# A change to a kernel

A Trainium2 kernel in raw Bass. Each change is traced through the code before it is run; then its result is given, and at the end why.

## The inputs

From the reference program:

~~~python
D_MODEL = 1024
BATCH = 1
SEQ = 1024
DEPTH = 1
MIX_WIDTH = D_MODEL
HEAD_DIM = 64
ATT_WIDTH = MIX_WIDTH // 2
ATT_HEADS = ATT_WIDTH // HEAD_DIM
IDX_HEADS = 4
IDX_DIM = HEAD_DIM
TOPK_MAX = 256
Q_BLOCK = 128
ROPE_THETA = 10000.0
INDEXER_SCALE = (IDX_HEADS ** -0.5) * (IDX_DIM ** -0.5)
SSD_WIDTH = MIX_WIDTH - ATT_WIDTH
SSD_HEAD_DIM = 64
SSD_HEADS = SSD_WIDTH // SSD_HEAD_DIM
SSD_GROUPS = 2
D_STATE = 64
CONV_WIDTH = 4
CONV_CH = SSD_WIDTH + 2 * SSD_GROUPS * D_STATE
CHUNK = 128
N_GROUPS_MOE = 4
EXPERTS_PER_GROUP = 4
N_EXPERTS = N_GROUPS_MOE * EXPERTS_PER_GROUP
TOP_K_IN_GROUP = 2
EXPERT_FF = 256
ALPHA = (2 * DEPTH) ** 0.25
BETA = (8 * DEPTH) ** -0.25
LN_EPS = 1e-5
IN_SPLIT_SIZES = (ATT_WIDTH, HEAD_DIM, HEAD_DIM, IDX_HEADS * IDX_DIM, IDX_DIM, IDX_HEADS, SSD_WIDTH, CONV_CH, SSD_HEADS)
IN_WIDTH = sum(IN_SPLIT_SIZES)
IN_SPLIT_POINTS = tuple(int(v) for v in np.cumsum(IN_SPLIT_SIZES)[:-1])
DEPTH_2 = 2
GRID_W = 64
NA_WIN_H = 8
NA_WIN_W = 16
def setup_inputs(seed=0):
    out = dict(first_inputs(seed))
    for name, value in second_inputs(seed + 1).items():
        if name != "x":
            out[name + "_2"] = value
    return out
def setup_inputs(seed=0):
    import zlib
    import numpy as np
    out = dict(_drawn_inputs(seed))
    spreads = {}
    factors = {'b_route_group': 5.802, 'b_route_expert': 5.144, 'swa_sink_2': 8.0, 'mla_q_norm_2': 2.681}
    for name, (base, spread) in spreads.items():
        noise = np.random.default_rng([zlib.crc32(name.encode()), seed]).standard_normal(out[name].shape)
        drawn = base * np.exp(spread * noise) if base else spread * noise
        out[name] = jnp.asarray(drawn.astype(out[name].dtype))
    for name, factor in factors.items():
        out[name] = (out[name] * factor).astype(out[name].dtype)
    return out
~~~

## The kernel

This version passes the check below. Parts that the changes do not touch are left out, as marked.

~~~python
from contextlib import ExitStack
import numpy as np
import concourse.bass as bass
from concourse import mybir
# ... lines 5 to 10 stand in the diff
P = 128
S = 1024
D = 1024
T = S // P
KD = D // P
HALF = 512
BANK = 512
HEADS = 8
HD = 64
IDX_HEADS = 4
INDEXER_SCALE = (IDX_HEADS ** -0.5) * (HD ** -0.5)
TOPK = 256
SSD_HEADS = 8
STATE = 64
CONV = 4
EXPERTS = 16
FF = 256
ALPHA = 2.0 ** 0.25
LN_EPS = 1e-5
ROWS_Z = 512
V0, IW0, DT0 = 0, 64, 68
SMALL = 76
ROPE_CHUNKS = 8
XBC_CHUNKS = 6
LAYERS = 2
RMS_EPS = 1e-6
GRID_W = 64
GRID_H = S // GRID_W
NA_HEADS = 4
NA_H = 8
# ... lines 41 to 43 left out
OTHER_CHUNKS = (0, 1, 2, 3, 6)
# ... lines 45 to 49 left out
BLOCKS = (2 * S - EXPERTS) // P + EXPERTS
RAW_SLOTS = 3
class Book:
    def __init__(self, nc):
        self.nc = nc
        self.before = None
        self.count = 0
class Stage:
# ... lines 58 to 61 left out
    def __enter__(self):
        book = self.book
        nc = book.nc
        book.count += 1
        self.own = ExitStack()
        self.sems = [self.own.enter_context(nc.semaphore(f"{n}_{book.count}")) for n in self.names]
        self.opened = ExitStack()
        block = self.opened.enter_context(nc.Block(no_gpsimd_drain=False))
        old = book.before.sems if book.before else []
        @block.sync
        def _(sp):
            for s in old:
                sp.sem_clear(s)
            for to, what in self.meanwhile:
                sp.dma_start(to, what).then_inc(self.sems[-1], 16)
        self.block = block
        return (block, *(self.sems[:-1] if self.meanwhile else self.sems))
    def __exit__(self, kind, value, trace):
        if kind is not None:
# ... lines 81 to 88 left out
        self.book.before = self
        return False
class Chain:
    def __init__(self, eng, sem):
        self.eng, self.sem, self.n = eng, sem, 0
    def step(self, ins):
        ins.then_inc(self.sem, 1)
        self.n += 1
        self.eng.wait_ge(self.sem, self.n)
def tile(t, size=P):
    return slice(t * size, (t + 1) * size)
def spread(ap, shape):
    return ap.unsqueeze(len(shape) - 1).broadcast_to(shape)
def turn(book, ps, ident, rows, turned, width, gain=None, meanwhile=()):
    nc = book.nc
    chunks = width // P
    groups = [(c, h) for c in range(chunks) for h in range(2)]
    with Stage(book, "turned_full", "read_by_act", "read_by_dve", meanwhile=meanwhile) as (block, full, by_act, by_dve):
        @block.tensor
        def _(pe):
            for g, (c, h) in enumerate(groups):
# ... lines 110 to 119 left out
        def _(act):
            for g, (c, h) in enumerate(groups):
                if g % 2 == 0:
                    act.wait_ge(full, g + 1)
                    out = turned[:, c, tile(h, HALF)]
                    if gain is None:
                        nc.scalar.activation(out, ps[:, g % 8, :], ACT.Copy).then_inc(by_act, 1)
                    else:
                        nc.scalar.activation(out, ps[:, g % 8, :], ACT.Copy, scale=gain[:, c:c + 1]).then_inc(by_act, 1)
        @block.vector
        def _(dve):
            for g, (c, h) in enumerate(groups):
                if g % 2 == 1:
                    dve.wait_ge(full, g + 1)
                    out = turned[:, c, tile(h, HALF)]
                    if gain is None:
# ... lines 136 to 139 left out
def root_mean_squares(book, rows, segments, eps, stats, junk, source=None, meanwhile=()):
# ... lines 141 to 144 left out
    with Stage(book, "rows_in0", "rows_in1", "rows_in2", "rows_in3", "squares", "means", "roots", "dve_steps",
               meanwhile=meanwhile) as (block, rows_in0, rows_in1, rows_in2, rows_in3, squares, means, roots, steps):
        rows_in = [rows_in0, rows_in1, rows_in2, rows_in3]
        if source is not None:
# ... lines 149 to 153 left out
        def _(act):
            for t in range(T):
                if source is not None:
                    act.wait_ge(rows_in[t // 2], 16)
                for j, (a, b) in enumerate(segments):
                    if t * n + j >= 2:
                        act.wait_ge(squares, t * n + j - 1)
                    nc.scalar.activation(junk[:, (t * n + j) % 2, 0:b - a], rows[:, t, a:b], ACT.Square,
                                         accum_out=ss[:, t, j:j + 1]).then_inc(squares, 1)
# ... lines 163 to 166 left out
        def _(dve):
            chain = Chain(dve, steps)
            dve.wait_ge(squares, T * n)
            for j, (a, b) in enumerate(segments):
                ins = nc.vector.tensor_scalar(ss[:, :, j], ss[:, :, j], 1.0 / (b - a), eps, ALU.mult, ALU.add)
                if j == n - 1:
                    ins.then_inc(means, 1)
                else:
                    chain.step(ins)
            dve.wait_ge(roots, 1)
            chain.step(nc.vector.reciprocal(root, root))
            for t in range(T):
                for j, (a, b) in enumerate(segments):
                    nc.vector.tensor_scalar(rows[:, t, a:b], rows[:, t, a:b], root[:, t, j:j + 1], None, ALU.mult)
def turn_split(book, ps, ident, rows, high, low, width, gain=None):
    nc = book.nc
    groups = [(c, h) for c in range(width // P) for h in range(2)]
    with Stage(book, "turned_full", "high_ready", "low_ready") as (block, full, high_ready, low_ready):
        @block.tensor
        def _(pe):
            for g, (c, h) in enumerate(groups):
                if g >= 8:
                    pe.wait_ge(low_ready, g - 7)
# ... lines 190 to 193 left out
        def _(act):
            for g, (c, h) in enumerate(groups):
                act.wait_ge(full, g + 1)
                out = high[:, c, tile(h, HALF)]
                if gain is None:
                    nc.scalar.activation(out, ps[:, g % 8, :], ACT.Copy).then_inc(high_ready, 1)
                else:
                    nc.scalar.activation(out, ps[:, g % 8, :], ACT.Copy, scale=gain[:, c:c + 1]).then_inc(high_ready, 1)
        @block.vector
        def _(dve):
            for g, (c, h) in enumerate(groups):
# ... lines 205 to 207 left out
                if gain is None:
                    nc.vector.tensor_tensor(out, ps[:, g % 8, :], top, ALU.subtract).then_inc(low_ready, 1)
                else:
                    nc.vector.scalar_tensor_tensor(out=out, in0=ps[:, g % 8, :], scalar=gain[:, c:c + 1], in1=top,
                                                   op0=ALU.mult, op1=ALU.subtract).then_inc(low_ready, 1)
# ... lines 213 to 219 left out
def rotate(book, ps, turner, cos, sin, raw, chunks, parts=P):
    nc = book.nc
    order, chunks = chunks, len(chunks)
# ... lines 223 to 255 left out
def attend_pairs(book, ps, ident, pairs, scale, widest, tables=None):
    nc = book.nc
    N = len(pairs)
    halves = [(pair["keys"] + BANK - 1) // BANK for pair in pairs]
    half_first = [sum(halves[:p]) for p in range(N)]
    chunks = [pair["keys"] // P for pair in pairs]
    groups = [(2 * n + 3) // 4 for n in chunks]
# ... lines 263 to 271 left out
    with ExitStack() as ctx, Stage(
# ... lines 273 to 276 left out
        sb = lambda name, shape: ctx.enter_context(nc.sbuf_tensor(f"{name}{book.count}", shape, F32))
# ... lines 278 to 286 left out
        over = sb("over", [P, 2, 2])
# ... lines 288 to 297 left out
        def _(pe):
            def score(p):
# ... lines 300 to 349 left out
        def _(act):
            def exponentials(p):
# ... lines 352 to 357 left out
                for i in range(2):
                    nc.scalar.activation(probs[:, p % 2, i, 0:pair["keys"]], logits[:, p % 2, i, 0:pair["keys"]], ACT.Exp,
                                         scale=scale, bias=less[:, p % 4, i:i + 1],
                                         accum_out=total[:, p % 4, i:i + 1]).then_inc(probs_ready, 1)
# ... lines 362 to 386 left out
        def _(dve):
            chain = Chain(dve, steps)
            def maxima(p):
# ... lines 390 to 394 left out
                for h in range(halves[p]):
                    u, cols = half_first[p] + h, columns(p, h)
                    dve.wait_ge(scores_full, u + 1)
                    for i in range(2):
                        ins = nc.vector.tensor_tensor_reduce(
# ... lines 400 to 406 left out
                if pair["sink"] is not None:
                    chain.step(nc.vector.scalar_tensor_tensor(out=m, in0=m, scalar=scale, in1=pair["sink"], op0=ALU.mult,
                                                              op1=ALU.max))
                    if p >= 4:
                        dve.wait_ge(sink_done, sum(1 for x in pairs[:p - 3] if x["sink"] is not None))
                    nc.vector.tensor_tensor(rest[:, p % 4, :], pair["sink"], m, ALU.subtract)
                    nc.vector.tensor_scalar(less[:, p % 4, :], m, -1.0, None, ALU.mult).then_inc(logits_ready, 1)
                else:
                    nc.vector.tensor_scalar(less[:, p % 4, :], m, -scale, None, ALU.mult).then_inc(logits_ready, 1)
            def write(p):
# ... lines 417 to 420 left out
                if pair["sink"] is not None:
                    dve.wait_ge(sink_done, sum(1 for x in pairs[:p + 1] if x["sink"] is not None))
# ... lines 423 to 426 left out
                nc.vector.tensor_tensor(pair["out"].rearrange("p (h d) -> p h d", d=HD),
                                        ps[:, 7, tile(p % 2)].rearrange("p (h d) -> p h d", d=HD),
                                        spread(over[:, p % 2, :], [P, 2, HD]), ALU.mult).then_inc(written, 1)
# ... lines 430 to 456 left out
def attend_latent(book, ps, ident, q, k, v, mix, scale, meanwhile):
    nc = book.nc
    H, PAIRS = MLA_HEADS, MLA_HEADS // 2
    N = T * H
    with ExitStack() as ctx, Stage(
            book, "scores_full", "logits_ready", "probs_ready", "turned_full", "act_copied", "dve_copied",
            "values_full", "pairs_copied", "back_full", "written", "dve_steps", meanwhile=meanwhile) as (
            block, scores_full, logits_ready, probs_ready, turned_full, act_copied, dve_copied, values_full,
            pairs_copied, back_full, written, steps):
        sb = lambda name, shape: ctx.enter_context(nc.sbuf_tensor(f"{name}{book.count}", shape, F32))
# ... lines 467 to 472 left out
        over = sb("over", [P, 2, 2])
        @block.tensor
        def _(pe):
            def score(n):
# ... lines 477 to 499 left out
            score(0)
            score(1)
            for n in range(N):
# ... lines 503 to 511 left out
                if n + 2 < N:
                    score(n + 2)
# ... lines 514 to 520 left out
        def _(act):
            def exponentials(n):
# ... lines 523 to 529 left out
                nc.scalar.activation(probs[:, n % 2, :], source, ACT.Exp, scale=scale, bias=less[:, n % 4:n % 4 + 1],
                                     accum_out=total[:, p % 4, i:i + 1]).then_inc(probs_ready, 1)
            def copy_pair(p):
# ... lines 533 to 535 left out
                nc.scalar.activation(pair_out[:, p % 2, :], ps[:, 6, tile(p % 2)], ACT.Copy).then_inc(pairs_copied, 1)
            exponentials(0)
            exponentials(1)
            for n in range(N):
# ... lines 540 to 542 left out
                nc.scalar.activation(turned[:, n % 4, 0:HALF], ps[:, 4, :], ACT.Copy).then_inc(act_copied, 1)
# ... lines 544 to 549 left out
        def _(dve):
            chain = Chain(dve, steps)
            def maxima(n):
                for b in range(2):
                    dve.wait_ge(scores_full, 2 * n + b + 1)
                    ins = nc.vector.tensor_reduce(top[:, n % 2, b:b + 1], ps[:, 2 * (n % 2) + b, :], AX.X, ALU.max)
                chain.step(ins)
                if n >= 4:
                    dve.wait_ge(probs_ready, n - 3)
                nc.vector.tensor_scalar(less[:, n % 4:n % 4 + 1], top[:, n % 2, 0:1], top[:, n % 2, 1:2], -scale, ALU.max,
                                        ALU.mult).then_inc(logits_ready, 1)
            def write(p):
# ... lines 562 to 565 left out
                chain.step(nc.vector.reciprocal(over[:, p % 2, :], total[:, p % 4, :]))
                dve.wait_ge(back_full, p + 1)
                nc.vector.tensor_tensor(mix[:, t, 256 + j * P:256 + (j + 1) * P].rearrange("p (h d) -> p h d", d=HD),
                                        ps[:, 7, tile(p % 2)].rearrange("p (h d) -> p h d", d=HD),
                                        spread(over[:, p % 2, :], [P, 2, HD]), ALU.mult).then_inc(written, 1)
# ... lines 571 to 582 left out
def project_index(book, ps, A, xt, raw, small):
    nc = book.nc
    with ExitStack() as ctx, Stage(book, "x_in0", "x_in1", "w_in", "w_rows_in", "full", "read") as (
# ... lines 586 to 615 left out
                last.then_inc(full, 1)
                g += 1
        @block.scalar
        def _(act):
            g = 0
            for h in range(2):
                for chunk in INDEX_CHUNKS:
                    act.wait_ge(full, g + 1)
                    nc.scalar.activation(raw[:, chunk, tile(h, HALF)], ps[:, g, :], ACT.Copy).then_inc(read, 1)
                    g += 1
            for t in range(T):
                act.wait_ge(full, g + 1)
                nc.scalar.activation(small[:, t, :], ps[:, g % 8, 0:SMALL], ACT.Copy).then_inc(read, 1)
                g += 1
def choose_keys(book, ps, A, xt, raw, small, xbc, z, masks, moff):
    nc = book.nc
    chunks = [raw[:, c, :] for c in OTHER_CHUNKS] + [xbc[:, c, CONV - 1:] for c in range(XBC_CHUNKS)]
    M = len(chunks)
    pieces = [(0, 3), (3, 7), (7, M)]
    piece_of = [n for n, (a, b) in enumerate(pieces) for _ in range(a, b)]
    groups = [(m, h) for m in range(M) for h in range(2)] + [(None, t) for t in range(T)]
    order = []
    done = 0
    for t in range(2, T):
        order.append(("scores", t))
        if t >= 3:
            order.append(("project", done))
            done += 1
# ... lines 644 to 652 stand in the diff
        wz = wt[:, 0:4, :, :].rearrange("p m k c -> p (m k c)").rearrange("p (k w) -> p k w", w=ROWS_Z)
        causal = sb("causal", [P, P])
        iw = sb("iw", [P, T, IDX_HEADS])
        relu = sb("relu", [P, 4, S])
        sign = sb("sign", [P, NT])
        less_wanted = sb("less_wanted", [P, NT])
        found = sb("found", [P, NT])
# ... lines 660 to 665 stand in the diff
            for n, (a, b) in enumerate(pieces):
                sp.dma_start(wt[:, a:b], A["w_turned"][:, a:b]).then_inc(w_in[n], 16)
            sp.wait_ge(projected, 8)
            sp.dma_start(wz, A["w_rows_z"]).then_inc(w_z_in, 16)
        @block.gpsimd
        def _(pool):
            nc.gpsimd.memset(xbc[:, :, 0:CONV - 1], 0.0).then_inc(edge_zero, 1)
        @block.tensor
        def _(pe):
            n = 0
            for what, i in order:
                if what == "project":
                    m, part = groups[i]
                    if i >= 4:
                        pe.wait_ge(kept, i - 3)
                    if m is None:
                        pe.wait_ge(w_z_in, 16)
                    else:
                        pe.wait_ge(w_in[piece_of[m]], 16)
                    for k in range(KD):
                        if m is None:
                            lhs, rhs = xt[:, k, tile(part)], wz[:, k, :]
                        else:
                            lhs, rhs = wt[:, m, k, :], xt[:, k, tile(part, HALF)]
                        last = nc.tensor.matmul(ps[:, 4 + i % 4, :], lhs, rhs, start=(k == 0), stop=(k == KD - 1))
                    last.then_inc(projected, 1)
                    continue
                keys = (i + 1) * P
                for h in range(IDX_HEADS):
                    half = slice((h % 2) * HD, (h % 2 + 1) * HD)
                    if n >= 2:
                        pe.wait_ge(positive, n - 1)
                    for b in range((keys + BANK - 1) // BANK):
                        lo, hi = b * BANK, min((b + 1) * BANK, keys)
                        last = nc.tensor.matmul(ps[:, 2 * (n % 2) + b, 0:hi - lo], raw[half, 4 + h // 2, tile(i)],
# ... lines 701 to 715 stand in the diff
                    act.wait_ge(full, n + 1)
                    if n >= 4:
                        act.wait_ge(scored, n - 3)
# ... lines 719 to 724 stand in the diff
            chain.step(nc.vector.tensor_scalar(iw[:, :, :], small[:, :, IW0:IW0 + IDX_HEADS], INDEXER_SCALE, None,
                                               ALU.mult))
            dve.wait_ge(causal_in, 16)
            for t in range(2):
                mask = masks[:, moff[t]:moff[t] + (t + 1) * P]
# ... lines 730 to 736 stand in the diff
                for h in range(IDX_HEADS):
                    dve.wait_ge(positive, n + 1)
                    if h == 0:
                        ins = nc.vector.tensor_scalar(sc, relu[:, n % 4, 0:keys], iw[:, t, h:h + 1], None, ALU.mult)
                    else:
                        ins = nc.vector.scalar_tensor_tensor(out=sc, in0=relu[:, n % 4, 0:keys],
                                                             scalar=iw[:, t, h:h + 1], in1=sc, op0=ALU.mult,
                                                             op1=ALU.add)
                    ins.then_inc(scored, 1)
                    n += 1
                    dve.wait_ge(scored, n)
# ... lines 748 to 763 stand in the diff
                ins = nc.vector.tensor_scalar(col(less_wanted, n), col(sign, n), float(width - 2 * TOPK + 1),
                                              -float(width - TOPK + 1), ALU.mult, ALU.add)
# ... lines 766 to 786 stand in the diff
                nc.vector.tensor_scalar(equal, sc, col(bound, n), None, ALU.is_equal)
                chain.step(nc.vector.tensor_scalar(above, sc, col(bound, n), -float(TOPK), ALU.is_gt, ALU.add,
                                                   accum_out=col(found, n)))
                chain.step(nc.vector.tensor_scalar(col(found, n), col(found, n), -1.0, None, ALU.mult))
                chain.step(nc.vector.tensor_tensor_scan(place, equal, equal, 0.0, ALU.add, ALU.max))
                chain.step(nc.vector.scalar_tensor_tensor(out=equal, in0=place, scalar=col(found, n), in1=equal,
                                                          op0=ALU.is_le, op1=ALU.mult))
                chain.step(nc.vector.tensor_tensor(above, above, equal, ALU.add))
                chain.step(nc.vector.tensor_scalar(sc, above, 0.0, HIDE, ALU.is_equal, ALU.mult))
def convolve(book, A, xbc, mixed, z):
    nc = book.nc
    with ExitStack() as ctx, Stage(book, "taps_in", "dve_steps", "summed", "done") as (
            block, taps_in, steps, summed, done):
        taps = ctx.enter_context(nc.sbuf_tensor("taps", [P, XBC_CHUNKS, CONV], F32))
        bias = ctx.enter_context(nc.sbuf_tensor("conv_bias", [P, XBC_CHUNKS], F32))
        acc = ctx.enter_context(nc.sbuf_tensor("conv_acc", [P, 2, S], F32))
        @block.sync
        def _(sp):
            sp.dma_start(taps[:, :, :], A["conv_w"]).then_inc(taps_in, 16)
            sp.dma_start(bias[:, :], A["conv_b"]).then_inc(taps_in, 16)
        @block.vector
        def _(dve):
            chain = Chain(dve, steps)
            dve.wait_ge(taps_in, 32)
            for m in range(XBC_CHUNKS):
                if m >= 2:
                    dve.wait_ge(done, m - 1)
                a = acc[:, m % 2, :]
                chain.step(nc.vector.tensor_scalar(a, xbc[:, m, 0:S], taps[:, m, 0:1], None, ALU.mult))
                for j in range(1, CONV):
                    ins = nc.vector.scalar_tensor_tensor(out=a, in0=xbc[:, m, j:j + S], scalar=taps[:, m, j:j + 1],
                                                         in1=a, op0=ALU.mult, op1=ALU.add)
                    if j < CONV - 1:
                        chain.step(ins)
                ins.then_inc(summed, 1)
        @block.scalar
        def _(act):
# ... lines 824 to 826 left out
            for m in range(XBC_CHUNKS):
                act.wait_ge(summed, m + 1)
                nc.scalar.activation(mixed[:, m, :], acc[:, m % 2, :], ACT.Silu,
                                     bias=bias[:, m:m + 1]).then_inc(done, 1)
def state_space(book, ps, A, ident, ones, mixed, small, z, ssd):
    nc = book.nc
    H = SSD_HEADS
    G = H // 2
    with ExitStack() as ctx:
        sb = lambda name, shape: ctx.enter_context(nc.sbuf_tensor(name, shape, F32))
# ... lines 837 to 839 left out
        bias = sb("dt_bias", [P, H])
# ... lines 841 to 855 left out
        with Stage(book, "consts_in", "full", "read", "exp_a", "exp_x", "one_more", "logged", "dt_ready",
                   "adt_ready", "cum_full", "cum_read", "fades", "dve_steps") as (
                block, consts_in, full, read, exp_a, exp_x, one_more, logged, dt_ready, adt_ready, cum_full,
                cum_read, fades, steps):
            raw_dt = small[:, :, DT0:DT0 + H]
            @block.sync
            def _(sp):
                for to, what in ((upto, A["upto"]), (bias, A["dt_bias"].broadcast_to([P, H])),
                                 (a_log, A["a_log"].broadcast_to([P, H])), (skip, A["d_skip"].broadcast_to([P, H])),
                                 (norm_w, A["ssd_norm_w"].broadcast_to([P, BANK]))):
                    sp.dma_start(to[:, :], what).then_inc(consts_in, 16)
# ... lines 867 to 884 left out
            def _(act):
# ... lines 886 to 888 left out
                nc.scalar.activation(u1[:, :, :], u1[:, :, :], ACT.Exp, scale=-1.0).then_inc(exp_a, 1)
                act.wait_ge(one_more, 1)
                nc.scalar.activation(u3[:, :, :], u2[:, :, :], ACT.Ln).then_inc(logged, 1)
                for g in range(T * 2):
# ... lines 893 to 895 left out
                    nc.scalar.activation(xs[:, t, part * HALF:part * HALF + w], ps[:, g % 8, 0:w],
                                         ACT.Copy).then_inc(read, 1)
# ... lines 898 to 902 left out
            def _(dve):
                chain = Chain(dve, steps)
                dve.wait_ge(consts_in, 96)
                over = bias[:, :].unsqueeze(1).broadcast_to([P, T, H])
                chain.step(nc.vector.tensor_tensor(dt[:, :, :], raw_dt, over, ALU.add))
# ... lines 908 to 914 left out
                chain.step(nc.vector.tensor_scalar(cum[:, :, :], u2[:, :, :], 0.0, None, ALU.is_equal))
# ... lines 916 to 932 left out
        with Stage(book, "a_upto_ready", "spans_full", "spans_ready", "pairs_full", "pairs_ready", "x_ready",
                   "inner_full", "outer_full", "state_full", "state_ready", "decayed", "skip_ready", "y_ready",
                   "gated", "squares", "means", "roots", "pool_steps", "dve_steps") as (
                block, a_upto_ready, spans_full, spans_ready, pairs_full, pairs_ready, x_ready, inner_full,
                outer_full, state_full, state_ready, decayed, skip_ready, y_ready, gated, squares, means, roots,
                pool_steps, steps), ExitStack() as inner:
            sb = lambda name, shape: inner.enter_context(nc.sbuf_tensor(name, shape, F32))
# ... lines 940 to 951 left out
            def _(pe):
# ... lines 953 to 963 left out
                def inside(c):
                    if c >= 1:
                        pe.wait_ge(pairs_ready, 2 * c)
                    for g in range(2):
                        half = slice(g * STATE, (g + 1) * STATE)
# ... lines 969 to 1001 left out
            def _(act):
                def square(c):
# ... lines 1004 to 1006 left out
                    nc.scalar.activation(junk[:, c % 2, :], ssd[:, c, :], ACT.Square,
                                         accum_out=ss[:, c:c + 1]).then_inc(squares, 1)
                for c in range(T):
# ... lines 1010 to 1012 left out
                    for h in range(H):
                        ins = nc.scalar.activation(spans[:, h, :], ps[:, h // 4, tile(h % 4)], ACT.Exp,
                                                   bias=less_cum[:, c, h:h + 1])
                    ins.then_inc(spans_ready, 1)
# ... lines 1017 to 1043 left out
            def _(dve):
# ... lines 1045 to 1064 left out
                for c in range(T):
# ... lines 1066 to 1082 left out
                    if c >= 1:
                        for g in range(2):
                            part = slice(g * 256, (g + 1) * 256)
                            ins = nc.vector.tensor_tensor(heads(yo[:, part]), heads(ps[:, 5 + 2 * g, 0:256]),
# ... lines 1087 to 1103 left out
def mix_out_square(book, ps, A, mine, ident, high, low, w, gain_row, gain, rows, stats, junk, logit):
    nc = book.nc
    units = [(h, slice(4 * q, 4 * q + 4)) for h in range(2) for q in range(2)]
    with ExitStack() as ctx, Stage(book, "w_in2", "w_in3", "rows_in0", "rows_in1", "rows_in2",
# ... lines 1108 to 1119 left out
        kept = [kept0, kept1, kept2, kept3]
        SEGMENTS = [(0, 256), (256, 640), (640, 1024)]
        w_high = ctx.enter_context(nc.sbuf_tensor(f"w_high{book.count}", [P, KD, D], F32R))
        w_low = ctx.enter_context(nc.sbuf_tensor(f"w_low{book.count}", [P, KD, D], F32R))
# ... lines 1124 to 1127 left out
        ss_groups = ctx.enter_context(nc.sbuf_tensor("ss_groups", [P, T, 3], F32))
# ... lines 1129 to 1204 left out
        def _(act):
            def group_square(t):
                for j, (a, b) in enumerate(SEGMENTS):
                    if t >= 2:
                        act.wait_ge(group_squares, 3 * (t - 2) + j + 1)
                    nc.scalar.activation(junk[:, t % 2, a:b], rows[:, t, a:b], ACT.Square, scale=(b - a) ** -0.5,
                                         accum_out=ss_groups[:, t, j:j + 1]).then_inc(group_squares, 1)
# ... lines 1212 to 1226 left out
            def square(t):
# ... lines 1228 to 1231 left out
                nc.scalar.activation(junk[:, t % 2, :], rows[:, t, :], ACT.Square,
                                     accum_out=ss[:, t:t + 1]).then_inc(squares, 1)
# ... lines 1234 to 1333 left out
def mix_out_norm(book, ps, A, ident, high, low, rows, gain, shift, stats, logit):
    nc = book.nc
    W = logit.shape[2]
    units = [(h, slice(4 * q, 4 * q + 4)) for h in range(2) for q in range(2)]
    with ExitStack() as ctx, Stage(book, "w_in0", "w_in1", "w_in2", "w_in3", "rows_in0", "rows_in1", "rows_in2",
# ... lines 1339 to 1348 left out
        w_high = ctx.enter_context(nc.sbuf_tensor(f"w_high{book.count}", [P, KD, D], F32R))
        w_low = ctx.enter_context(nc.sbuf_tensor(f"w_low{book.count}", [P, KD, D], F32R))
        turned = ctx.enter_context(nc.sbuf_tensor("turned_tiles", [P, 2, KD, P], F32))
        w_route = ctx.enter_context(nc.sbuf_tensor("w_route", [P, KD, W], F32))
        bias = ctx.enter_context(nc.sbuf_tensor("b_route", [P, W], F32))
        bn = ctx.enter_context(nc.sbuf_tensor(f"bn{book.count}", [P, T, 2, 6], F32))
# ... lines 1355 to 1468 left out
        def _(dve):
            chain = Chain(dve, steps)
            def moments_of(t):
                for c in range(2):
                    ins = nc.vector.bn_stats(bn[:, t, c, :], rows[:, t, tile(c, HALF)])
# ... lines 1474 to 1524 left out
def route_one(book, logit, picked, weights):
    nc = book.nc
    GR, PER = 4, 4
    with ExitStack() as ctx, Stage(book, "shifted", "exps", "dve_steps") as (block, shifted, exps, steps):
        sb = lambda name, shape: ctx.enter_context(nc.sbuf_tensor(name, shape, F32))
# ... lines 1530 to 1548 left out
        def _(dve):
# ... lines 1550 to 1557 left out
            groups = logit[:, :, 0:GR]
# ... lines 1559 to 1564 left out
            for g in range(GR):
                of_group = logit[:, :, GR + g * PER:GR + (g + 1) * PER]
                to = inner if g == 0 else tmp
# ... lines 1568 to 1587 left out
def place_tokens(book, ps, A, picked, ones, slots, block_tokens, block_expert, block_slot, expert_ends, raw):
    nc = book.nc
    E = EXPERTS
    with ExitStack() as ctx, Stage(book, "consts_in", "counted_ready", "sums_full", "onehots_ready", "tokens_full",
                                   "dve_steps") as (block, consts_in, counted_ready, sums_full, onehots_ready,
                                                    tokens_full, steps):
        sb = lambda name, shape: ctx.enter_context(nc.sbuf_tensor(name, shape, F32))
        upto = sb("upto_p", [P, P])
        count = sb("count", [P, P])
# ... lines 1597 to 1599 left out
        before = sb("before", [P, T, E])
        pos = sb("pos", [P, T, E])
        n_e = sb("n_e", [P, E])
        over = sb("over_e", [P, E, 8])
# ... lines 1604 to 1606 left out
        past = sb("past", [P, BLOCKS, E])
# ... lines 1608 to 1710 left out
        sb = lambda name, shape, dt=F32: ctx.enter_context(nc.sbuf_tensor(name, shape, dt))
# ... lines 1712 to 1715 left out
        taken = sb("taken_1", [P, D])
# ... lines 1717 to 1788 left out
                def step(b, half):
                    if there(b + 3):
                        gather(b + 3)
                    if there(b + 2):
                        low_down(b + 2, half)
# ... lines 1794 to 1849 left out
                def step(b, half):
                    if there(b + 1):
                        up(b + 1, 1 - half, (0, 1))
                    turn_hid(b)
                    if there(b + 1):
                        up(b + 1, 1 - half, (2, 3))
                    if there(b + 2):
                        turn_rows(b + 2)
                    down(b, half)
# ... lines 1859 to 1890 left out
                def keep(b, half):
                    act.wait_ge(down_used, 2 * b + 2)
                    if not isinstance(b, int) or b >= 2:
                        act.wait_ge(stored[half], 8 * (b - half))
                    nc.scalar.activation(out[:, half, 0:HALF], ps[:, 5, :], ACT.Copy).then_inc(out_by_act, 1)
# ... lines 1896 to 1904 left out
                def step(b, half):
                    s, more = b + 2, there(b + 2)
                    if more:
                        slot = begin(s)
                        high_up(s, slot, 0)
                    if not isinstance(b, int) or b >= 1:
                        store(b - 1, 1 - half)
                    high_hid(b)
                    if more:
                        high_up(s, slot, 1)
                        high_up(s, slot, 2)
                    if there(b + 1):
                        gate(b + 1, 1 - half)
                    if more:
                        high_x(s, half)
                        high_up(s, slot, 3)
                        high_down(s, slot, half)
                    keep(b, half)
# ... lines 1923 to 1958 left out
                def keep(b, half):
                    dve.wait_ge(down_used, 2 * b + 2)
                    if not isinstance(b, int) or b >= 2:
                        dve.wait_ge(stored[half], 8 * (b - half))
                    nc.vector.tensor_copy(out[:, half, HALF:D], ps[:, 6, :]).then_inc(out_by_dve, 1)
                def step(b, half):
                    s, more = b + 2, there(b + 2)
                    if more:
                        slot = slot_of(dve, s)
                        low_up(s, slot, 0)
                    low_hid(b)
                    if more:
                        low_up(s, slot, 1)
                        low_up(s, slot, 2)
                    if there(b + 1):
                        hidden(b + 1, 1 - half)
                    if more:
                        low_x(s, half)
                        low_up(s, slot, 3)
                        low_down(s, slot, half)
                    keep(b, half)
# ... lines 1980 to 1988 left out
def combine_norm(book, A, slots, weights, rows, gain, shift, stats, after):
    nc = book.nc
    with ExitStack() as ctx, Stage(book, "scaled", "added", "consts_in", "moments", "roots", "inverses", "dve_steps",
                                   "gained", "divided", "shifted", "stored") as (
            block, scaled, added, consts_in, moments, roots, inverses, steps, gained, divided, shifted, stored):
        part = ctx.enter_context(nc.sbuf_tensor("part", [P, 4, D], F32))
        bn = ctx.enter_context(nc.sbuf_tensor("bn_combine", [P, T, 2, 6], F32))
# ... lines 1996 to 2066 left out
def project_two(book, ps, A, layer, ident, high, low, qk, rows_out, scratch, band, sink, stats, meanwhile):
    nc = book.nc
    SLOTS, BANKS = 3, 6
    W = 2 * P
# ... lines 2071 to 2076 left out
    groups = [(0, 0), (1, 0), (0, 1), (1, 1)]
# ... lines 2078 to 2090 left out
    with ExitStack() as ctx, Stage(book, "rows_in0", "rows_in1", "rows_in2", "rows_in3", "rows_in4", "rows_in5",
# ... lines 2092 to 2101 left out
        w_high = ctx.enter_context(nc.sbuf_tensor("w_unit_high", [P, SLOTS, UNIT], F32R))
        w_low = ctx.enter_context(nc.sbuf_tensor("w_unit_low", [P, SLOTS, UNIT], F32R))
# ... lines 2104 to 2307 left out
def latent_heads(book, ps, A, layer, ident, lat, k_rope, q, k, v, stats):
    nc = book.nc
    H = MLA_HEADS
# ... lines 2311 to 2325 left out
        sb = lambda name, shape: ctx.enter_context(nc.sbuf_tensor(name, shape, F32))
# ... lines 2327 to 2475 left out
        sb = lambda name, shape, dt=F32: ctx.enter_context(nc.sbuf_tensor(name, shape, dt))
# ... lines 2477 to 2532 left out
        sb = lambda name, shape, dt=F32: ctx.enter_context(nc.sbuf_tensor(name, shape, dt))
        w_high = sb("high_ring", [P, RING, 2048], F32R)
        w_low = sb("low_ring", [P, RING, 2048], F32R)
        taken = sb("taken", [P, D])
# ... lines 2537 to 2757 left out
        chunks = 5 if 2 <= t <= 5 else 4
        dr = 2 * first - 2 * t + NA_H - 1
        keys = slice(first * P, (first + chunks) * P)
# ... lines 2761 to 2771 left out
        keys = (t + 1) * P
# ... lines 2773 to 2782 left out
        keys = slice(lo * P, (hi + 1) * P)
        at = (lo - t + 1) * P
        add = band[:, at:at + (hi - lo + 1) * P]
# ... lines 2786 to 2792 left out
def block_one(book, ps, A, ident, ones, stats):
    nc = book.nc
    moff = [P * t * (t + 1) // 2 for t in range(T)]
    sb = lambda ctx, name, shape: ctx.enter_context(nc.sbuf_tensor(name, shape, F32))
    with ExitStack() as mid:
# ... lines 2798 to 2802 left out
            masks = sb(choice, "masks", [P, moff[T - 1] + S])
# ... lines 2804 to 2825 left out
        with ExitStack() as part:
# ... lines 2827 to 2829 left out
            low = part.enter_context(nc.sbuf_tensor("mix_low", [P, KD, S], F32R))
# ... lines 2831 to 2860 left out
    sb = lambda ctx, name, shape, dt=F32: ctx.enter_context(nc.sbuf_tensor(name, shape, dt))
    with ExitStack() as ctx:
        taken_in = ctx.enter_context(nc.semaphore("taken_in"))
        summed = ctx.enter_context(nc.semaphore("summed"))
# ... lines 2865 to 2954 left out
        ps = ctx.enter_context(nc.psum_tensor("ps", [P, 8, BANK], F32))
# ... lines 2956 to 3093 left out
~~~

## The check

Each version is built for the chip and then run in the instruction-level simulator with its race detector on. The run must end, and the outputs must be finite and agree with the reference within bounds. A version can fail by a data race, a semaphore race, a deadlock, NaN or inf, wrong values, a read of memory that it has not written, or a refusal by the build. The simulator fills memory that was never written with NaN and refuses most reads of bytes that still belong to an earlier tile.

## Change 1, to the kernel above

~~~diff
--- before.py
+++ after.py
@@ -5,6 +5,9 @@
 F32 = mybir.dt.float32
 F32R = mybir.dt.float32r
 U32 = mybir.dt.uint32
+U16 = mybir.dt.uint16
+I16 = mybir.dt.int16
+BF16 = mybir.dt.bfloat16
 ALU = mybir.AluOpType
 ACT = mybir.ActivationFunctionType
 AX = mybir.AxisListType
@@ -644,9 +647,18 @@
     order += [("project", g) for g in range(done, len(groups))]
     tiles = range(2, T)
     NT = len(tiles)
+    ND = NT - 2
+    NA = 2
+    HIGH_BITS, LOW_BITS = 15, 16
+    counted = 0
+    while order[counted][0] != "scores" or order[counted][1] != T - 1:
+        counted += 1
+    scoring, later = order[:counted + 1], [i for _, i in order[counted + 1:]]
     with ExitStack() as ctx, Stage(book, "causal_in", "w_in0", "w_in1", "w_in2", "w_z_in", "edge_zero", "projected",
-                                   "kept", "full", "positive", "scored", "dve_steps") as (
-            block, causal_in, w_in0, w_in1, w_in2, w_z_in, edge_zero, projected, kept, full, positive, scored, steps):
+                                   "kept", "full", "positive", "scored", "dve_steps", "to_count", "act_steps", "high_found", "low_ready",
+                                   "low_found") as (
+            block, causal_in, w_in0, w_in1, w_in2, w_z_in, edge_zero, projected, kept, full, positive, scored, steps,
+            to_count, act_steps, high_found, low_ready, low_found):
         w_in = [w_in0, w_in1, w_in2]
         sb = lambda name, shape: ctx.enter_context(nc.sbuf_tensor(name, shape, F32))
         wt = sb("wt", [P, M, KD, P])
@@ -660,6 +672,15 @@
         edge = ctx.enter_context(nc.sbuf_tensor("edge", [P, NT], U32))
         refused = ctx.enter_context(nc.sbuf_tensor("refused", [P, NT], U32))
         bound = sb("bound", [P, NT])
+        wanted_high = sb("wanted_high", [P, NA])
+        wanted_low = sb("wanted_low", [P, NA])
+        edge_high = sb("edge_high", [P, NA])
+        edge_low = sb("edge_low", [P, NA])
+        high = sb("found_high", [P, NA])
+        past = sb("past_high", [P, NA])
+        summed = sb("summed_signs", [P, NA])
+        taken = sb("taken_bit", [P, NA])
+        low_key = ctx.enter_context(nc.sbuf_tensor("low_key", [P, NA, S], U16))
         @block.sync
         def _(sp):
             sp.dma_start(causal[:, :], A["causal"]).then_inc(causal_in, 16)
@@ -701,15 +722,41 @@
                                                 raw[half, 7, lo:hi], start=True, stop=True)
                     last.then_inc(full, 1)
                     n += 1
+        score = [masks[:, moff[t]:moff[t] + (t + 1) * P] for t in tiles]
+        upper = [sc.bitcast(I16)[:, 1::2] for sc in score[ND:]]
+        lower = [sc.bitcast(U16)[:, 0::2] for sc in score[ND:]]
+        over = relu[:, 3, :].bitcast(BF16)
         @block.scalar
         def _(act):
+            chain = Chain(act, act_steps)
+            def keep(i):
+                m, part = groups[i]
+                act.wait_ge(projected, i + 1)
+                out = z[:, part, :] if m is None else chunks[m][:, tile(part, HALF)]
+                nc.scalar.activation(out, ps[:, 4 + i % 4, :], ACT.Copy).then_inc(kept, 1)
+            def count(keys, edges, into):
+                for n in range(NA):
+                    width = score[ND + n].shape[1]
+                    ins = nc.scalar.activation(over[:, n * S:n * S + width], keys[n], ACT.Sign,
+                                               bias=edges[:, n:n + 1], accum_out=into[:, n:n + 1])
+                chain.step(ins)
+            def search(keys, edges, wanted, bits):
+                for b in range(bits - 1, -1, -1):
+                    count(keys, edges, summed)
+                    for n in range(NA):
+                        ins = nc.scalar.activation(taken[:, n:n + 1], summed[:, n:n + 1], ACT.Sign,
+                                                   bias=wanted[:, n:n + 1])
+                    chain.step(ins)
+                    for n in range(NA):
+                        ins = nc.scalar.activation(edges[:, n:n + 1], taken[:, n:n + 1], ACT.Identity,
+                                                   bias=edges[:, n:n + 1], scale=-(2.0 ** (b - 1)))
+                    chain.step(ins)
+                    if b % 2 == 0 and later:
+                        keep(later.pop(0))
             n = 0
-            for what, i in order:
+            for what, i in scoring:
                 if what == "project":
-                    m, part = groups[i]
-                    act.wait_ge(projected, i + 1)
-                    out = z[:, part, :] if m is None else chunks[m][:, tile(part, HALF)]
-                    nc.scalar.activation(out, ps[:, 4 + i % 4, :], ACT.Copy).then_inc(kept, 1)
+                    keep(i)
                     continue
                 keys = (i + 1) * P
                 for h in range(IDX_HEADS):
@@ -719,6 +766,24 @@
                     flat = ps[:, 2 * (n % 2):2 * (n % 2) + 2, :].rearrange("p a b -> p (a b)")
                     nc.scalar.activation(relu[:, n % 4, 0:keys], flat[:, 0:keys], ACT.Relu).then_inc(positive, 1)
                     n += 1
+            keep(later.pop(0))
+            act.wait_ge(to_count, 1)
+            search(upper, edge_high, wanted_high, HIGH_BITS)
+            for n in range(NA):
+                ins = nc.scalar.activation(high[:, n:n + 1], edge_high[:, n:n + 1], ACT.Identity, scale=-1.0)
+                nc.scalar.activation(past[:, n:n + 1], edge_high[:, n:n + 1], ACT.Copy, bias=-0.5)
+            ins.then_inc(high_found, 1)
+            act.wait_ge(high_found, 1)
+            count(upper, past, summed)
+            for n in range(NA):
+                ins = nc.scalar.activation(wanted_low[:, n:n + 1], summed[:, n:n + 1], ACT.Identity,
+                                           bias=wanted_low[:, n:n + 1])
+            chain.step(ins)
+            act.wait_ge(low_ready, 1)
+            search([low_key[:, n, 0:score[ND + n].shape[1]] for n in range(NA)], edge_low, wanted_low, LOW_BITS)
+            act.sem_inc(low_found, 1)
+            while later:
+                keep(later.pop(0))
         @block.vector
         def _(dve):
             chain = Chain(dve, steps)
@@ -730,7 +795,6 @@
                 if t:
                     nc.vector.memset(mask[:, 0:t * P], 0.0)
                 nc.vector.tensor_copy(mask[:, t * P:], causal[:, :])
-            score = [masks[:, moff[t]:moff[t] + (t + 1) * P] for t in tiles]
             n = 0
             for sc, t in zip(score, tiles):
                 keys = (t + 1) * P
@@ -748,16 +812,16 @@
                 chain.step(nc.vector.tensor_tensor(sc[:, t * P:keys], sc[:, t * P:keys], causal[:, :], ALU.add))
             def col(ap, n):
                 return ap[:, n:n + 1]
-            flags = relu[:, :, :].rearrange("p a b -> p (a b)").bitcast(mybir.dt.bfloat16)
-            def count(op, edges, start):
-                for n, sc in enumerate(score):
+            flags = relu[:, :, :].rearrange("p a b -> p (a b)").bitcast(BF16)
+            def count(op, edges, start, some):
+                for n, sc in enumerate(some):
                     at = moff[tiles[n]] - moff[2]
                     ins = nc.vector.tensor_scalar(flags[:, at:at + sc.shape[1]], sc,
                                                   edges if isinstance(edges, float) else col(edges, n),
                                                   start if isinstance(start, float) else col(start, n), op, ALU.add,
                                                   accum_out=col(found, n))
                 chain.step(ins)
-            count(ALU.is_ge, 0.0, -float(TOPK))
+            count(ALU.is_ge, 0.0, -float(TOPK), score)
             chain.step(nc.vector.tensor_scalar(sign[:, :], found[:, :], 0.0, None, ALU.is_ge))
             for n, t in enumerate(tiles):
                 width = (t + 1) * P
@@ -766,21 +830,45 @@
             chain.step(ins)
             chain.step(nc.vector.tensor_scalar(sign[:, :], sign[:, :], 2.0, -1.0, ALU.mult, ALU.add))
             nc.vector.memset(edge[:, :].bitcast(F32), 2.0)
-            for n, sc in enumerate(score):
-                ins = nc.vector.tensor_scalar(sc, sc, col(sign, n), None, ALU.mult)
+            nc.vector.memset(edge_high[:, :], 0.5 - 2.0 ** (HIGH_BITS - 1))
+            nc.vector.memset(edge_low[:, :], 0.5 - 2.0 ** (LOW_BITS - 1))
+            for n in range(NA):
+                width = score[ND + n].shape[1]
+                for to, start in ((wanted_high, width + 1), (wanted_low, 2 * width + 1)):
+                    nc.vector.tensor_scalar(col(to, n), col(less_wanted, ND + n), 2.0, float(start), ALU.mult, ALU.add)
+            for n in reversed(range(NT)):
+                ins = nc.vector.tensor_scalar(score[n], score[n], col(sign, n), None, ALU.mult)
+                if n == ND:
+                    ins.then_inc(to_count, 1)
             chain.step(ins)
             for b in range(30, -1, -1):
-                count(ALU.is_ge, edge[:, :].bitcast(F32), less_wanted)
-                chain.step(nc.vector.tensor_scalar(refused[:, :], found[:, :], 0.0, float(1 << b), ALU.is_lt,
+                count(ALU.is_ge, edge[:, :].bitcast(F32), less_wanted, score[:ND])
+                chain.step(nc.vector.tensor_scalar(refused[:, 0:ND], found[:, 0:ND], 0.0, float(1 << b), ALU.is_lt,
                                                    ALU.mult))
                 if b:
-                    chain.step(nc.vector.scalar_tensor_tensor(out=edge[:, :], in0=refused[:, :], scalar=1 << (b - 1),
-                                                              in1=edge[:, :], op0=ALU.bitwise_xor,
-                                                              op1=ALU.bitwise_xor))
+                    chain.step(nc.vector.scalar_tensor_tensor(out=edge[:, 0:ND], in0=refused[:, 0:ND],
+                                                              scalar=1 << (b - 1), in1=edge[:, 0:ND],
+                                                              op0=ALU.bitwise_xor, op1=ALU.bitwise_xor))
                 else:
-                    chain.step(nc.vector.tensor_tensor(edge[:, :], edge[:, :], refused[:, :], ALU.bitwise_xor))
-            chain.step(nc.vector.tensor_tensor(bound[:, :], edge[:, :].bitcast(F32), sign[:, :], ALU.mult))
+                    chain.step(nc.vector.tensor_tensor(edge[:, 0:ND], edge[:, 0:ND], refused[:, 0:ND],
+                                                       ALU.bitwise_xor))
+                if b == 12:
+                    dve.wait_ge(high_found, 1)
+                    for n in range(NA):
+                        ins = nc.vector.scalar_tensor_tensor(out=low_key[:, n, 0:score[ND + n].shape[1]], in0=upper[n],
+                                                             scalar=col(high, n), in1=lower[n], op0=ALU.is_equal,
+                                                             op1=ALU.mult)
+                    ins.then_inc(low_ready, 1)
+            halves = edge[:, ND:NT].bitcast(U16).rearrange("p (n w) -> p n w", w=2)
             for n, sc in enumerate(score):
+                if n == ND:
+                    dve.wait_ge(low_found, 1)
+                    nc.vector.tensor_scalar(halves[:, :, 0], edge_low[:, :], -1.0, None, ALU.mult)
+                    chain.step(nc.vector.tensor_scalar(halves[:, :, 1], edge_high[:, :], -1.0, None, ALU.mult))
+                if n in (0, ND):
+                    some = slice(n, ND if n == 0 else NT)
+                    chain.step(nc.vector.tensor_tensor(bound[:, some], edge[:, some].bitcast(F32), sign[:, some],
+                                                       ALU.mult))
                 width = sc.shape[1]
                 above, equal, place = (relu[:, j, 0:width] for j in range(3))
                 chain.step(nc.vector.tensor_scalar(sc, sc, col(sign, n), None, ALU.mult))
~~~

### Trace

1. Hunks in order.
   - Dtypes U16, I16 and BF16 are added.
   - `choose_keys` gains ND=4, NA=2, a split of `order` into `scoring` and `later`, and semaphores to_count, act_steps, high_found, low_ready, low_found.
   - New SBUF buffers: eight [P,2] fp32 columns and `low_key` [P,2,1024] u16.
   - The scalar queue gains `keep`, `count` and `search` over `upper` and `low_key` (`upper`/`lower` are 16-bit views of score tiles t=6,7), with `over`=relu[:,3] as bf16 scratch.
   - The scalar tail does a high search, `high`/`past`, a count, a low search and the remaining keeps.
   - `score` moves out of the vector function, and `count` there takes `some`.
   - The vector loop covers only 4 tiles, builds `low_key` at b==12, and joins `halves` at the end.

2. Order split. tiles=2..7, NT=6. `order` is scores2, scores3, project0, ..., scores7, project4, then 5..29 (11 chunks × 2 + 8 = 30 groups). `scoring` ends at scores7, so `later`=[4..29], 26 entries. The first `keep(4)` waits projected≥5; TensorE's project 4 waits kept≥1, met by keep(0). keep(5) needs project 5, which waits kept≥2. The keep order equals the project order, so the bank rotation 4+i%4 is unchanged. The z groups wait on w_z_in, issued after projected≥8, and group 7 needs only kept≥4. No cycle appears here.

3. Cross waits. The vector queue posts to_count without waiting on any late keep. The scalar queue then searches 15 bits (keeps at b=14,12,...,0: 8) and posts high_found. The vector queue waits for that after b==12, posts low_ready, and the scalar queue searches 16 bits (8 keeps at most) and posts low_found. The vector queue waits for low_found only at n==4 of the final loop. The remaining 9 keeps come after. Every wait has an earlier producer, so deadlock is closed.

4. Scratch overlap. `flags` spans relu as 8192 bf16. The first vector count uses offsets up to moff[7]+1024−moff[2] = 3584+1024−384 = 4224, ending in relu[:,2]. `over` is bf16 elements 6144..8191. Its widths are 896 at 0 and 1024 at S, which fit in 2048. The last loop uses relu[:,0..2]. Earlier vector reads of relu[:,3] precede to_count. No collision.

5. First reads of the columns. edge_high, edge_low, wanted_high and wanted_low are written by the vector queue before the sign multiply at n=5 and n=4. The loop runs reversed, so to_count on n==ND comes after both tiles 7 and 6 are multiplied, and the Trainium skill states that VectorE's queue is strict FIFO. `summed`, `taken`, `high`, `past` are written by the scalar queue before being read there. `less_wanted` is chained ahead.

6. Arithmetic of the high search. edge starts at 0.5−16384. For a count c of keys at or above the threshold, accum = 2c−width. wanted_high = 2·lw+width+1, so the tested sum is 2(c+lw)+1, odd and never zero. Steps run ±8192 (b=14) to ±0.5 (b=0), ending at −t with t in 0..32767. Could −0.0 break it, being −32768 as int16? It matters only if the wanted key is zero; then t falls to 0 and the low part to 0, giving bound 0, and the final vector comparisons are on floats. Negatives sort below every threshold. The values fit.

7. Low search. past = −t−0.5, so summed = 2c1−width, and wanted_low becomes 2(lw+c1)+width+1. Non-matching keys are 0 in low_key, and the lowest tested threshold is 0.5, so they are never counted. edge_low ends at −(0..65535). `halves` column 0 is the low half, matching `lower`=[0::2]; column 1 the high. Sound.

8. Chaining inside `search`. `count` steps on the second activation, the two taken columns step on the second, the edges on the second. ScalarE is a strict FIFO, so the last one's completion covers its predecessor. Each read of summed, taken and edges follows a wait. Closed.

9. The tail between the searches. In order: n=0: high0, past0; n=1: `ins`=high1, then past1. `ins.then_inc(high_found, 1)` attaches to high1, because the `past` line is not assigned to `ins`. So past1 is issued after the signalling instruction and carries no increment. `act.wait_ge(high_found, 1)` passes when high1 finishes. Next `count(upper, past, summed)`: its n=0 activation reads past[:,0:1], which precedes high1 and is covered. Its n=1 activation reads past[:,1:2] as `bias`. Which line orders that with past1?

10. No chain.step lies between them; the next is at the end of that count, after the read. high_found is never raised by past1. The n=0 count between carries no increment and nothing waits on it. Does queue FIFO close it? The Trainium skill, under the VectorE drain, reports that same-engine program order does not make a read-after-write safe, including a ScalarE accumulator output used as the next op's `scale`; it needs a semaphore, though one intervening op hid the VectorE case on silicon. Here one activation of 896 elements does intervene, which may save the value on a chip, but it is not an ordering by a semaphore. A detector that counts completions sees a write of past[:,1] and a read of it that no wait separates.

11. Other neighbours. low_found is raised by `sem_inc` on the sequencer after a chain wait on the last edges, so edge_low is complete. `wanted_low` is stepped before the low search. `low_key` is posted by the second build, covering the first. The vector queue's re-multiplication of tiles 6,7 by sign follows low_found, after all scalar reads of `upper`. `halves` is stepped by its second write. `edge` columns 4,5 were memset well before. Closed.

12. Legality and space. Strided 16-bit SBUF reads are element-aligned. `Copy` takes an immediate bias, Identity a pointer. low_key adds 4 KiB per partition; the total cannot be formed from the printed lines.

13. Weighing. Values, deadlock and scratch are sound on the printed lines. The one open access is past[:,1:2], written after the instruction that signals, and it arises on every run. The forecast is a data race on that column; what remains for a pass is that the detector accepts in-order execution across one intervening activation.

Verdict before the run: it fails with a data race (chance of passing: 27 in 100).

### Result

The version failed with a data race.

~~~text
RaceCondition: Single-core race (core 0)
READ(past_high) without proper synchronization with prior op WRITE(past_high) which is Activation instruction #145, but this READ is only synchronized with Activation instructions through #144.
Prior Instruction I-938 : ACT Activation out=[dt.float32@past_high_set+1:[[2, 128], [1, 1]]] in=[dt.float32@edge_high_set+1:[[2, 128], [1, 1]], -0.5, 1, 0] func=ActivationFunctionType.Copy 
Current Instruction I-941 : ACT Activation out=[dt.bfloat16@relu_set+7168:[[8192, 128], [1, 1024]], dt.float32@summed_signs_set+1:[[2, 128], [1, 1]]] in=[dt.int16@masks_set+7169:[[9216, 128], [2, 1024]], dt.float32@past_high_set+1:[[2, 128], [1, 1]], 1, 0] func=ActivationFunctionType.Sign  update:S[act_steps_5]++1
~~~

## Trying a fix

Steps 9 and 10 found it: I-938, Activation #145, is the `Copy` into past_high column 1; I-941 reads it as bias. `high_found` rides on #144, `high`'s second column. The increment belongs on the last `past` write, which also covers `high` for both waiters.

~~~diff
--- before.py
+++ after.py
@@ -771,6 +771,6 @@
             search(upper, edge_high, wanted_high, HIGH_BITS)
             for n in range(NA):
-                ins = nc.scalar.activation(high[:, n:n + 1], edge_high[:, n:n + 1], ACT.Identity, scale=-1.0)
-                nc.scalar.activation(past[:, n:n + 1], edge_high[:, n:n + 1], ACT.Copy, bias=-0.5)
+                nc.scalar.activation(high[:, n:n + 1], edge_high[:, n:n + 1], ACT.Identity, scale=-1.0)
+                ins = nc.scalar.activation(past[:, n:n + 1], edge_high[:, n:n + 1], ACT.Copy, bias=-0.5)
             ins.then_inc(high_found, 1)
             act.wait_ge(high_found, 1)
~~~

The wait on `high_found` now reaches #145, so both `past` columns and both `high` columns are finished before the scalar count and the vector build of `low_key`. No instruction, buffer or semaphore count is added. The other groups already signal on their last write. What remains is a fault behind the first stop: in the low search, the 16-bit conversion in `halves`, or an access in a left-out line. Chance of passing: 86 in 100.

The patched version passed the check.

The run confirms that the detector, the values and the ending hold once `high_found` rides on the second `past` write; the patched version was not run on a chip. The patch cures the fault: the wait now covers both columns of `past` and of `high`. It adds no instruction; the vector queue's `low_key` build now also waits for that last small write, which it does not read. The whole change is kept.

## Why change 1 failed

An increment on a compute instruction stands for the instruction that carries it and, on one in-order engine, for the compute instructions before it, not for a later one. The rule comes from the detector's message and from the Trainium skill's page "VectorE: DVE Perf Modes", by which engine order alone does not make a same-engine read-after-write safe. Before the change the vector queue did the whole search, with a `chain.step` on the last write of each group that later instructions read. Whether a chip would read a stale bias across the intervening count is unclear; not run.

The trace in hindsight. Steps 9 and 10 decided it: step 9 saw that the second `past` is unsignalled, and step 10 saw that no wait separates it from the n=1 read. Step 5 slips in one point on which the verdict does not rest: `high` is read by the vector queue, behind `high_found`, and not by the scalar queue. The recount agrees with the trace: 30 groups, 26 left in `later`, 8 keeps in each search and 9 at the end, 4224 flag elements against scratch from 6144, 4 KiB for `low_key`. The patched version's pass supports the closings on waits, scratch and values in the simulator; it settles nothing about a chip. Step 12's space total rested on lines that are not printed, and the build settles that it fits.

To carry over. When one increment stands for several writes on one engine, check that it rides on the last of those writes to be issued. The wait does not cover a write issued after the carrier, so a read of that write needs an order of its own, such as another increment and wait or, on the same engine, an explicit drain.
